# A change to a kernel

A Trainium2 kernel in raw Bass for eight cores. Each change is traced through the code before it is run; then its result is given, and at the end why.

## The inputs

From the reference program:

~~~python
D_MODEL = 1024
BATCH = 4
SEQ = 8192
DEPTH = 1
GRID_W = 64
CTX_LEN = 256
HEAD_DIM = 64
N_HEADS_DIFF = 8
N_HEADS_NA = 8
DIFF_QK_WIDTH = N_HEADS_DIFF * 2 * HEAD_DIM
DIFF_V_WIDTH = N_HEADS_DIFF * 2 * HEAD_DIM
NA_WIDTH = N_HEADS_NA * HEAD_DIM
IN_WIDTH = 2 * DIFF_QK_WIDTH + DIFF_V_WIDTH + 3 * NA_WIDTH + 2 * D_MODEL
NA_KH = 8
NA_KW = 16
Q_BLOCK = 128
ROPE_BASE = 10000.0
N_GROUPS = 4
EXPERTS_PER_GROUP = 8
N_EXPERTS = N_GROUPS * EXPERTS_PER_GROUP
TOP_K_IN_GROUP = 2
EXPERT_HIDDEN = 512
NORM_EPS = 1e-6
kernel_name = "hybrid_diffattn_natten_hmoe_block"
def setup_inputs(seed: int = 0) -> dict:
    key = jax.random.key(seed)
    ks = jax.random.split(key, 32)
    f32 = jnp.float32
    L, D = DEPTH, D_MODEL
    def nrm(k, shape, scale):
        return jax.random.normal(k, shape, f32) * scale
    def gain(k, shape):
        return 1.0 + 0.02 * jax.random.normal(k, shape, f32)
    return {
        "x": nrm(ks[0], (BATCH, SEQ, D), 1.0),
        "c": nrm(ks[1], (BATCH, D), 1.0),
        "ctx": nrm(ks[2], (BATCH, CTX_LEN, D), 1.0),
        "c_ctx": nrm(ks[3], (D,), 1.0),
        "w_ada": nrm(ks[4], (L, D, 6 * D), 0.5 * D ** -0.5),
        "b_ada": nrm(ks[5], (L, 6 * D), 0.02),
        "norm1_w": gain(ks[6], (L, D)),
        "norm2_w": gain(ks[7], (L, D)),
        "w_in": nrm(ks[8], (L, D, IN_WIDTH), D ** -0.5),
        "q_norm_a": gain(ks[9], (L, HEAD_DIM)),
        "k_norm_a": gain(ks[10], (L, HEAD_DIM)),
        "lambda_q1": nrm(ks[11], (L, HEAD_DIM), 0.1),
        "lambda_k1": nrm(ks[12], (L, HEAD_DIM), 0.1),
        "lambda_q2": nrm(ks[13], (L, HEAD_DIM), 0.1),
        "lambda_k2": nrm(ks[14], (L, HEAD_DIM), 0.1),
        "subln_a": gain(ks[15], (L, 2 * HEAD_DIM)),
        "q_norm_b": gain(ks[16], (L, HEAD_DIM)),
        "k_norm_b": gain(ks[17], (L, HEAD_DIM)),
        "na_rel_bias": nrm(ks[18], (L, N_HEADS_NA, 2 * NA_KH - 1, 2 * NA_KW - 1), 0.1),
        "w_branch_a": nrm(ks[19], (L, DIFF_V_WIDTH, D), DIFF_V_WIDTH ** -0.5),
        "w_branch_b": nrm(ks[20], (L, NA_WIDTH, D), NA_WIDTH ** -0.5),
        "w_out": nrm(ks[21], (L, D, D), D ** -0.5),
        "w_router_group": nrm(ks[22], (L, D, N_GROUPS), D ** -0.5),
        "b_router_group": nrm(ks[23], (L, N_GROUPS), 0.01),
        "w_router_expert": nrm(ks[24], (L, N_GROUPS, D, EXPERTS_PER_GROUP), D ** -0.5),
        "b_router_expert": nrm(ks[25], (L, N_GROUPS, EXPERTS_PER_GROUP), 0.01),
        "w_expert_gate": nrm(ks[26], (L, N_EXPERTS, D, EXPERT_HIDDEN), D ** -0.5),
        "w_expert_up": nrm(ks[27], (L, N_EXPERTS, D, EXPERT_HIDDEN), D ** -0.5),
        "w_expert_down": nrm(ks[28], (L, N_EXPERTS, EXPERT_HIDDEN, D), EXPERT_HIDDEN ** -0.5),
    }
~~~

## The kernel

This version passes the check below. Parts that the changes do not touch are left out, as marked.

~~~python
import contextlib
import numpy as np
import concourse.bass as bass
import concourse.mybir as mybir
from concourse.bass_utils import run_bass_kernel_spmd
F32 = mybir.dt.float32
BF16 = mybir.dt.bfloat16
I32 = mybir.dt.int32
AF = mybir.ActivationFunctionType
ALU = mybir.AluOpType
AX = mybir.AxisListType
D = 1024
# ... lines 13 to 22 left out
class Buf:
    __slots__ = ("name", "lw", "rd")
    def __init__(self, name=""):
        self.name = name
        self.lw = None
        self.rd = []
class Prog:
# ... lines 30 to 39 left out
        self.waited = {e: {} for e in self.ENGS}
# ... lines 41 to 43 left out
    def _mksem(self, name):
        self.nsem += 1
        return self.stack.enter_context(self.nc.semaphore(f"{name}_{self.nsem}"))
# ... lines 47 to 49 left out
    def init_dma_pool(self, n, n_sw=8):
        for _ in range(n):
            self.dma_pool.append([self._mksem("dma"), 0])
        self.sw_pool = [[self._mksem("swdma"), 0] for _ in range(n_sw)]
# ... lines 54 to 62 left out
    def _wait(self, eng, h):
        if h is None:
            return
        sem, val, _ = h
# ... lines 67 to 92 left out
    def op(self, eng, fn, reads=(), writes=(), extra=(), inc=True):
        self._deps(eng, reads, writes, extra)
        self.ninstr += 1
        if not inc:
            self.q[eng].append(lambda e, fn=fn: fn(e))
            return None
        if self.cnt[eng] >= SEM_LIMIT:
            self._newsem(eng)
        self.cnt[eng] += 1
        sem = self.cur[eng]
        h = (sem, self.cnt[eng], eng)
        self.q[eng].append(lambda e, fn=fn, sem=sem: fn(e).then_inc(sem, 1))
        self._commit(h, reads, writes)
        return h
    def dma(self, eng, out, in_, reads=(), writes=(), extra=(), **kw):
        self._deps(eng, reads, writes, extra)
        slot = self._dma_slot(eng)
        if slot[1] > 0:
            self._wait(eng, (slot[0], slot[1], "dma"))
        if slot[1] >= SEM_LIMIT * 16:
            slot[0] = self._mksem("dma")
            slot[1] = 0
        sem = slot[0]
        slot[1] += 16
        h = (sem, slot[1], "dma")
        self.q[eng].append(lambda e, out=out, in_=in_, sem=sem, kw=kw:
                           e.dma_start(out=out, in_=in_, **kw).then_inc(sem, 16))
        self.ninstr += 1
        self._commit(h, reads, writes)
        return h
    def idma(self, fn, reads=(), writes=(), eng="pool"):
# ... lines 124 to 128 left out
            slot[0] = self._mksem("dma")
# ... lines 130 to 132 left out
        h = (sem, slot[1], "dma")
# ... lines 134 to 141 left out
    def flush(self):
        self.wait_all_dma("sync")
        with self.nc.Block() as block:
            m = {"sync": block.sync, "act": block.scalar, "pool": block.gpsimd,
                 "pe": block.tensor, "dve": block.vector}
            for e in self.ENGS:
                fns = self.q[e]
                if not fns:
                    continue
                def body(engine, fns=fns):
                    for f in fns:
                        f(engine)
                m[e](body)
        self.q = {e: [] for e in self.ENGS}
class Ctx:
    pass
def build(debug=(), upto=99, opts=None):
    opts = opts or {}
    nc = bass.Bass("TRN2", target_bir_lowering=False)
    K = Ctx()
    K.nc = nc
    def din(name, shape, dt=F32):
        return nc.dram_tensor(name, list(shape), dt, kind="ExternalInput").ap()
    def dscr(name, shape, dt):
        kind = "ExternalOutput" if name in debug else "Internal"
        return nc.dram_tensor(name, list(shape), dt, kind=kind).ap()
    I = {}
# ... lines 169 to 174 left out
    I["b_ada"] = din("b_ada", [1, 6 * D])
    I["norm1_w"] = din("norm1_w", [1, D])
    I["norm2_w"] = din("norm2_w", [1, D])
    I["w_in"] = din("w_in", [D, INW])
    for n in ("q_norm_a", "k_norm_a", "lambda_q1", "lambda_k1", "lambda_q2", "lambda_k2", "q_norm_b", "k_norm_b"):
        I[n] = din(n, [1, 64])
    I["subln_a"] = din("subln_a", [1, 128])
    I["nabias"] = din("nabias", [2, 8, 8, 128, 512])
    I["w_branch_a"] = din("w_branch_a", [D, D])
    I["w_branch_b"] = din("w_branch_b", [512, D])
    I["w_out"] = din("w_out", [D, D])
# ... lines 186 to 191 left out
    S = {}
    S["M"] = dscr("M", [2, 6 * D], F32)
    S["QTA"] = dscr("QTA", [8, 128, NOWN], BF16)
    S["KTA"] = dscr("KTA", [8, 128, NKA], BF16)
    S["VA"] = dscr("VA", [NKA, 1024], BF16)
    S["QTB"] = dscr("QTB", [4, 128, NOWN], BF16)
# ... lines 198 to 203 stand in the diff
    S["HX2"] = dscr("HX2", [NOWN, D], BF16)
    S["Y"] = dscr("Y", [NSLOT * 128, D], F32)
    S["WG16"] = dscr("WG16", [32 * 128, 8 * 512], BF16)
    S["WU16"] = dscr("WU16", [32 * 128, 8 * 512], BF16)
    S["WD16"] = dscr("WD16", [32 * 128, 4 * D], BF16)
    K.I, K.S, K.out = I, S, out
    with contextlib.ExitStack() as gst:
        P = Prog(nc, gst)
        P.init_dma_pool(12)
        K.P = P
        K.ident = gst.enter_context(nc.sbuf_tensor("ident", [128, 128], F32))
        K.identb = gst.enter_context(nc.sbuf_tensor("identb", [128, 128], BF16))
        K.b_ident = Buf("ident")
        K.b_identb = Buf("identb")
# ... lines 218 to 220 left out
             reads=[K.b_ident], writes=[K.b_ident])
        P.op("pool", lambda e: e.tensor_copy(K.identb[:], K.ident[:]), reads=[K.b_ident], writes=[K.b_identb])
        K.ccT = gst.enter_context(nc.sbuf_tensor("ccT", [128, 8, 2], F32))
        K.b_ccT = Buf("ccT")
        phase1(K)
# ... lines 226 to 234 stand in the diff
def load_bcast(K, P, tile, dram_row, buf):
    return P.dma("sync", tile, dram_row.partition_broadcast(128), writes=[buf])
def phase1(K):
    nc, P, I, S = K.nc, K.P, K.I, K.S
    with contextlib.ExitStack() as st:
        sb = lambda n, s, d: st.enter_context(nc.sbuf_tensor(n, s, d))
        ps = lambda n, s, d: st.enter_context(nc.psum_tensor(n, s, d))
        NCH = 9
        NXT = 3
        Wb = sb("p1_W", [128, 8, NCH * 512], BF16)
        b_W = [[Buf() for _ in range(8)] for _ in range(NCH)]
        winv = I["w_in"].rearrange("(kc p) n -> p kc n", p=128)
        def load_w(c):
            for kc in range(8):
                P.dma("pool", Wb[:, kc, c * 512:(c + 1) * 512], winv[:, kc, c * 512:(c + 1) * 512], writes=[b_W[c][kc]])
        xT = [sb(f"p1_xT{i}", [128, 8, 256], F32) for i in range(NXT)]
        b_xT = [Buf() for _ in range(NXT)]
# ... lines 252 to 254 left out
        b_xt = [Buf() for _ in range(3)]
# ... lines 256 to 259 left out
        b_rc, b_rs = [Buf() for _ in range(3)], [Buf() for _ in range(3)]
# ... lines 261 to 271 left out
        b_sq = [Buf() for _ in range(3)]
# ... lines 273 to 279 left out
        b_ra, b_rb, b_na, b_tn, b_ss8, b_r8 = [[Buf() for _ in range(NU)] for _ in range(6)]
        vg = [sb(f"p1_vg{i}", [128, 512], BF16) for i in range(6)]
        b_vg = [Buf() for _ in range(6)]
# ... lines 283 to 289 left out
        NPC = 5
        pc = [ps(f"p1_pc{i}", [128, 512], F32) for i in range(NPC)]
        b_pc = [Buf() for _ in range(NPC)]
        pRB = ps("p1_pRB", [128, 512], F32)
        b_pRB = Buf()
        pTb = [ps(f"p1_pTb{i}", [128, 8, 128], BF16) for i in range(2)]
        b_pTb = [Buf(), Buf()]
        cnt = {"pc": 0, "pTb": 0, "sq": 0, "vg": 0, "u": 0}
        groups = [(18 + j, "B") for j in range(14)] + [(32, "C")] + [(16, "B1"), (17, "B1")] + [(j, "A") for j in range(16)]
        NG = len(groups)
        chunks_of = {"B": [2, 3, 4, 5], "B1": [2, 3, 7, 4, 5, 8], "C": [2, 3, 7, 4, 5, 8], "A": [2, 3, 7, 4, 5, 8, 0, 1, 6]}
# ... lines 301 to 327 left out
        for h in range(2):
            P.dma("sync", bad[h], I["b_ada"][:, h * D:(h + 1) * D].partition_broadcast(2), writes=[b_bad[h]])
# ... lines 330 to 343 left out
        wav = I["w_ada"].rearrange("(kc p) n -> p kc n", p=128)
# ... lines 345 to 353 left out
        for kc in range(8):
# ... lines 355 to 357 left out
        for c in range(8):
            pi = c % NPC
# ... lines 360 to 422 left out
        def chunk(i, c):
# ... lines 424 to 427 left out
            pi = cnt["pc"] % NPC
# ... lines 429 to 470 left out
        def fin1(i, u):
            k = units[(i, u)]
            n = 16 if groups[i // 2][1] == "B" else 24
            P.op("dve", lambda e: e.tensor_scalar(out=ss8[k][:, 0:n], in0=ss8[k][:, 0:n], scalar1=1.0 / 64, scalar2=EPS,
                                                  op0=ALU.mult, op1=ALU.add), reads=[b_ss8[k]], writes=[b_ss8[k]])
            P.op("pool", lambda e: e.tensor_tensor(out=r8[k][:, 0:n], in0=ss8[k][:, 0:n], in1=nhalf[:, 0:n], op=ALU.pow),
                 reads=[b_ss8[k], b_c], writes=[b_r8[k]])
        def fin2(i, u):
            k = units[(i, u)]
            n = 16 if groups[i // 2][1] == "B" else 24
            t3 = tn[k][:].rearrange("p (a b) -> p a b", b=64)
            P.op("dve", lambda e: e.tensor_tensor(out=ra[k][:], in0=ra[k][:], in1=rb[k][:], op=ALU.add), reads=[b_ra[k], b_rb[k]], writes=[b_ra[k]])
# ... lines 483 to 487 left out
        def fin3(i, u):
# ... lines 489 to 492 left out
            for (nt, off, stg, b_stg) in ([(8, 0, stA[u][d], b_stA[u][d])] + ([] if kind == "B" else [(4, 8, stB[u][d], b_stB[u][d])])):
                qi = cnt["pTb"] % 2
                cnt["pTb"] += 1
                for jj in range(nt):
                    P.op("pe", lambda e, jj=jj, off=off, qi=qi: e.transpose(pTb[qi][:, jj, :], tn[k][:, (off + jj) * 128:(off + jj + 1) * 128], K.identb[:]),
                         reads=[b_tn[k], K.b_identb], writes=[b_pTb[qi]], inc=(jj == nt - 1))
                P.op("act", lambda e, nt=nt, qi=qi, stg=stg: e.copy(out=stg[:, :, t * 128:(t + 1) * 128], in_=pTb[qi][:, 0:nt, :]),
                     reads=[b_pTb[qi]], writes=[b_stg])
            if t == 1:
# ... lines 502 to 504 left out
                if kind != "B":
# ... lines 506 to 521 left out
        for g in range(NG):
# ... lines 523 to 526 left out
            for t in range(2):
                i = 2 * g + t
                for x, c in enumerate(ch):
# ... lines 530 to 536 left out
                    lastk = 3 if kind == "B" else 7
# ... lines 538 to 547 left out
def phase2(K, heads=range(8), qblocks=range(8), precast=True):
    nc, P, I, S = K.nc, K.P, K.I, K.S
    NKT = NKA // 128
    with contextlib.ExitStack() as st:
        sb = lambda n, s, d: st.enter_context(nc.sbuf_tensor(n, s, d))
        ps = lambda n, s, d: st.enter_context(nc.psum_tensor(n, s, d))
# ... lines 554 to 556 left out
        b_KT, b_QT, b_V = [Buf(), Buf()], [Buf(), Buf()], [Buf(), Buf()]
        for i in range(2):
            P.op("pool", lambda e, i=i: e.memset(V[i][:, :, 128:130], 1.0), writes=[b_V[i]])
        lv = sb("p2_lv", [128, 4, 64], F32)
        b_lv = Buf()
        for i, n in enumerate(("lambda_q1", "lambda_k1", "lambda_q2", "lambda_k2")):
# ... lines 563 to 569 left out
        P.op("dve", lambda e: e.tensor_reduce(out=lsum[:], in_=lprod[:], axis=AX.X, op=ALU.add), reads=[b_lam], writes=[b_lam])
        P.op("act", lambda e: e.activation(out=lsum[:], in_=lsum[:], func=AF.Exp), reads=[b_lam], writes=[b_lam])
        P.op("dve", lambda e: e.tensor_tensor(out=lam[:], in0=lsum[:, 0:1], in1=lsum[:, 1:2], op=ALU.subtract), reads=[b_lam], writes=[b_lam])
        P.op("dve", lambda e: e.tensor_scalar(out=lam[:], in0=lam[:], scalar1=LAM_INIT, scalar2=None, op0=ALU.add), reads=[b_lam], writes=[b_lam])
# ... lines 574 to 576 left out
        P.op("dve", lambda e: e.tensor_scalar(out=gsub[:], in0=gsub[:], scalar1=1.0 - LAM_INIT, scalar2=None, op0=ALU.mult),
             reads=[b_gsub], writes=[b_gsub])
        nhalf = sb("p2_nhalf", [128, 1], F32)
        b_nhalf = Buf()
        P.op("pool", lambda e: e.memset(nhalf[:], -0.5), writes=[b_nhalf])
# ... lines 582 to 588 stand in the diff
        pt = [sb(f"p2_pt{i}", [128, 1024], BF16) for i in range(NPT)]
        b_pt = [Buf() for _ in range(NPT)]
        def acc(j):
            return pO[j // 3][:, (j % 3) * 129:(j % 3) * 129 + 129]
        osb = [sb(f"p2_osb{i}", [128, 8, 129], F32) for i in range(2)]
        b_osb = [Buf(), Buf()]
# ... lines 595 to 609 left out
        def load_head(h, par):
            P.dma("sync", KT[par][:], S["KTA"][h], writes=[b_KT[par]])
            P.dma("sync", QT[par][:], S["QTA"][h], writes=[b_QT[par]])
            vv = S["VA"][:, h * 128:(h + 1) * 128].rearrange("(kt p) d -> p kt d", p=128)
            for k0 in range(0, NKT, 22):
                P.dma("sync", V[par][:, k0:k0 + 22, 0:128], vv[:, k0:k0 + 22, :], writes=[b_V[par]])
        heads = list(heads)
        qblocks = list(qblocks)
        its = [(hi, h, qb, kt) for hi, h in enumerate(heads) for qb in qblocks for kt in range(NKT)]
        def emit_S(n):
            if n >= len(its):
                return
            hi, h, qb, kt = its[n]
            par = hi % 2
            sp = n % 2
            P.op("pe", lambda e: e.matmul(pS[sp][:, 0:512], lhsT=KT[par][0:64, kt * 128:(kt + 1) * 128],
                                          rhs=QT[par][0:64, qb * 512:(qb + 1) * 512], start=True, stop=True, tile_position=(0, 0)),
                 reads=[b_KT[par], b_QT[par]], writes=[b_pS[sp]], inc=False)
            P.op("pe", lambda e: e.matmul(pS[sp][:, 512:1024], lhsT=KT[par][64:128, kt * 128:(kt + 1) * 128],
                                          rhs=QT[par][64:128, qb * 512:(qb + 1) * 512], start=True, stop=True, tile_position=(64, 0)),
# ... lines 630 to 638 stand in the diff
            P.op("dve", lambda e: e.tensor_tensor(out=o2s[:], in0=ob3[:, 4:8, 0:128], in1=rz[:, 4:8].unsqueeze(2).to_broadcast([128, 4, 128]), op=ALU.mult),
                 reads=[b_osb[oi], b_rz], writes=[b_f])
            P.op("dve", lambda e: e.tensor_tensor(out=o1s[:], in0=ob3[:, 0:4, 0:128], in1=rz[:, 0:4].unsqueeze(2).to_broadcast([128, 4, 128]), op=ALU.mult),
                 reads=[b_osb[oi], b_rz], writes=[b_f])
            P.op("dve", lambda e: e.tensor_tensor(out=o1s[:], in0=o1s[:], in1=o2s[:], op=ALU.subtract), reads=[b_f], writes=[b_f])
            P.op("dve", lambda e: e.tensor_tensor(out=osq[:], in0=o1s[:], in1=o1s[:], op=ALU.mult), reads=[b_f], writes=[b_f])
            P.op("dve", lambda e: e.tensor_reduce(out=oss[:], in_=osq[:], axis=AX.X, op=ALU.add), reads=[b_f], writes=[b_oss])
            P.op("dve", lambda e: e.tensor_scalar(out=oss[:], in0=oss[:], scalar1=1.0 / 128, scalar2=EPS, op0=ALU.mult, op1=ALU.add),
# ... lines 647 to 650 left out
            P.op("dve", lambda e: e.tensor_tensor(out=onb[oi][:], in0=o1s[:], in1=gsub[:].unsqueeze(1).to_broadcast([128, 4, 128]), op=ALU.mult),
                 reads=[b_f, b_gsub], writes=[b_on[oi]])
        def fin_part2(h, qb, oi):
            for qi in range(4):
                P.op("pe", lambda e, qi=qi: e.transpose(pTr[:, qi, :], onb[oi][:, qi, :], K.identb[:]),
                     reads=[b_on[oi], K.b_identb], writes=[b_pTr], inc=(qi == 3))
# ... lines 657 to 668 stand in the diff
                nch, dst = 4, S["WD16"]
            else:
                v = (I["w_expert_gate"] if m == "g" else I["w_expert_up"])[e].rearrange("(c p) n -> p c n", p=128)
                t3 = cst[m][par][:].rearrange("p (a b) -> p a b", b=512)
                nch, dst = 8, (S["WG16"] if m == "g" else S["WU16"])
# ... lines 674 to 698 stand in the diff
        fin = 0
        pending = None
        ucast = 0
        for n, (hi, h, qb, kt) in enumerate(its):
            par = hi % 2
            if qb == qblocks[0] and kt == 0 and hi + 1 < len(heads):
                load_head(heads[hi + 1], (hi + 1) % 2)
            sp = n % 2
            pi = n % NPT
            P.op("act", lambda e, sp=sp, pi=pi: e.activation(out=pt[pi][:], in_=pS[sp][:], func=AF.Exp, scale=0.125),
                 reads=[b_pS[sp]], writes=[b_pt[pi]])
            emit_S(n + 2)
            for j in range(8):
                half, qi = j // 4, j % 4
# ... lines 713 to 722 stand in the diff
                emit_cast(ucast)
                ucast += 1
            if kt == NKT - 1:
                if pending is not None:
                    fin_part2(*pending)
                oi = fin % 2
                fin += 1
                fin_part1(oi)
                pending = (h, qb, oi)
        if pending is not None:
            fin_part2(*pending)
# ... lines 734 to 737 left out
def phase3(K, pairs=range(4), slots=range(8)):
    nc, P, I, S = K.nc, K.P, K.I, K.S
    NKT = NKB // 128
    with contextlib.ExitStack() as st:
        sb = lambda n, s, d: st.enter_context(nc.sbuf_tensor(n, s, d))
        ps = lambda n, s, d: st.enter_context(nc.psum_tensor(n, s, d))
# ... lines 744 to 747 left out
        b_V2 = [[Buf(), Buf()] for _ in range(2)]
# ... lines 749 to 753 left out
        b_bstg = [Buf() for _ in range(8)]
        pairs = list(pairs)
        bunits = [(v, t, hh) for v in range(2) for t in range(8) for hh in range(2)]
        def load_pair(pi_):
# ... lines 758 to 760 left out
            vv = S["VB"][:, j * 128:(j + 1) * 128].rearrange("(kt p) (hh d) -> p kt hh d", p=128, hh=2)
# ... lines 762 to 776 left out
        pS = [ps(f"p3_pS{i}", [128, 1024], F32) for i in range(2)]
        b_pS = [Buf(), Buf()]
        pO = [ps(f"p3_pO{i}", [128, 512], F32) for i in range(2)]
        b_pO = Buf()
        pTr = ps("p3_pTr", [128, 8, 128], BF16)
        b_pTr = Buf()
        NPT = 3
        et = [sb(f"p3_et{i}", [128, 1024], BF16) for i in range(NPT)]
        b_et = [Buf() for _ in range(NPT)]
        pm = [sb(f"p3_pm{i}", [128, 1024], BF16) for i in range(NPT)]
        b_pm = [Buf() for _ in range(NPT)]
# ... lines 788 to 793 left out
        def acc(hh, qi):
            return pO[hh][:, qi * 65:qi * 65 + 65]
# ... lines 796 to 804 left out
        b_osb = [Buf(), Buf()]
# ... lines 806 to 810 left out
        def emit_S(m):
# ... lines 812 to 818 left out
            P.op("pe", lambda e: e.matmul(pS[sp][:, 0:512], lhsT=KT[0:64, kti * 128:(kti + 1) * 128],
                                          rhs=QT[0:64, s * 512:(s + 1) * 512], start=True, stop=True, tile_position=(0, 0)),
                 reads=[b_KT2[pp], b_QT2[pp]], writes=[b_pS[sp]], inc=False)
# ... lines 822 to 824 left out
        def fin_part1(oi):
            for hh in range(2):
                P.op("dve", lambda e, hh=hh: e.tensor_copy(osb[oi][:, hh, :], pO[hh][:, 0:260]), reads=[b_pO], writes=[b_osb[oi]])
            o4 = osb[oi][:].rearrange("p h (q c) -> p (h q) c", c=65)
            P.op("dve", lambda e: e.reciprocal(out=rz[:].unsqueeze(2), in_=o4[:, :, 64:65]), reads=[b_osb[oi]], writes=[b_rz])
            for hh in range(2):
                P.op("dve", lambda e, hh=hh: e.tensor_tensor(out=onb[oi][:, :, hh * 64:(hh + 1) * 64], in0=o4[:, hh * 4:(hh + 1) * 4, 0:64],
                                                             in1=rz[:, hh * 4:(hh + 1) * 4].unsqueeze(2).to_broadcast([128, 4, 64]), op=ALU.mult),
                     reads=[b_osb[oi], b_rz], writes=[b_on[oi]])
        def fin_part2(j, s, oi):
            for qi in range(4):
                P.op("pe", lambda e, qi=qi: e.transpose(pTr[:, qi, :], onb[oi][:, qi, :], K.identb[:]),
                     reads=[b_on[oi], K.b_identb], writes=[b_pTr], inc=(qi == 3))
            P.op("dve", lambda e: e.tensor_copy(oT[oi][:].rearrange("p (a b) -> p a b", b=128), pTr[:, 0:4, :]),
                 reads=[b_pTr], writes=[b_oT[oi]])
            P.dma("sync", S["OBT"][j][:, s * 512:(s + 1) * 512], oT[oi][:], reads=[b_oT[oi]])
        emit_S(0)
        emit_S(1)
        pending = None
        gd = ge = 8
        for m, (pi_, si, idx) in enumerate(its3):
# ... lines 846 to 848 left out
            if idx == 0:
                if si == 0:
# ... lines 851 to 857 left out
                    gd = ge = 0 if nxt is not None else 8
                    if nxt is not None:
                        load_pair(nxt)
                if nxt is not None:
# ... lines 862 to 869 left out
            sp, pi = m % 2, m % NPT
            P.op("act", lambda e, sp=sp, pi=pi: e.activation(out=et[pi][:], in_=pS[sp][:], func=AF.Exp, scale=0.125),
                 reads=[b_pS[sp]], writes=[b_et[pi]])
            emit_S(m + 2)
            if idx < 8:
                P.op("dve", lambda e, pi=pi, v=v, idx=idx, EB=EB: e.tensor_tensor(out=pm[pi][:], in0=et[pi][:],
                                                                                  in1=EB[:, v, idx, :, :].rearrange("p a b -> p (a b)"), op=ALU.mult),
                     reads=[b_et[pi], b_EB2[pp]], writes=[b_pm[pi]])
                src_t, b_src = pm[pi], b_pm[pi]
            else:
                src_t, b_src = et[pi], b_et[pi]
            for hh in range(2):
                for qi in range(4):
                    P.op("pe", lambda e, hh=hh, qi=qi, src_t=src_t, kti=kti, idx=idx, V=V: e.matmul(
                        acc(hh, qi), lhsT=src_t[:, hh * 512 + qi * 128: hh * 512 + (qi + 1) * 128], rhs=V[:, kti, hh, 0:65],
                        start=(idx == 0 and qi == 0), stop=(idx == 9), skip_group_check=True),
                         reads=[b_src] + b_V2[pp], writes=[b_pO], inc=(hh == 1 and qi == 3))
            if idx == 4 and pending is not None:
                fin_part2(*pending)
                pending = None
            if idx == 9:
                if pending is not None:
                    fin_part2(*pending)
                oi = fin % 2
                fin += 1
                fin_part1(oi)
                pending = (j, s, oi)
        if pending is not None:
            fin_part2(*pending)
        P.wait_all_dma("sync")
# ... lines 900 to 939 stand in the diff
        def load_blk(b):
# ... lines 941 to 955 stand in the diff
        ga1 = sb("p4_ga1", [128, D], F32)
        g2 = sb("p4_g2", [128, D], F32)
        sh2 = sb("p4_sh2", [128, D], F32)
        brt = sb("p4_brt", [128, 36], F32)
        b_ga1, b_g2, b_sh2, b_brt, b_c = Buf(), Buf(), Buf(), Buf(), Buf()
        xm = [sb(f"p4_xm{i}", [128, D], F32) for i in range(2)]
        b_xm = [Buf(), Buf()]
        load_bcast(K, P, ga1[:], S["M"][0:1, 2048:3072], b_ga1)
        load_bcast(K, P, sh2[:], S["M"][0:1, 3072:4096], b_sh2)
        load_bcast(K, P, g2[:], S["M"][0:1, 4096:5120], b_g2)
        load_bcast(K, P, xm[0][:], I["norm2_w"], b_xm[0])
        load_bcast(K, P, brt[:], I["b_router"], b_brt)
        P.op("dve", lambda e: e.scalar_tensor_tensor(out=g2[:], in0=g2[:], scalar=1.0, in1=xm[0][:], op0=ALU.add, op1=ALU.mult),
# ... lines 969 to 977 stand in the diff
        yT = [sb(f"p4_yT{i}", [128, 8, 512], BF16) for i in range(2)]
        b_yT = [Buf(), Buf()]
        junk = sb("p4_junk", [128, D], BF16)
        b_junk = Buf()
        ss = [sb(f"p4_ss{i}", [128, 1], F32) for i in range(2)]
# ... lines 983 to 987 left out
        b_hTf = Buf()
        hb = [sb(f"p4_hb{i}", [128, D], BF16) for i in range(2)]
        b_hb = [Buf(), Buf()]
        lgT = sb("p4_lgT", [36, 256], F32)
# ... lines 992 to 1019 stand in the diff
            yd = b % 2
            u0 = t * 128
            for c in range(2):
                for kc in range(8):
                    P.op("pe", lambda e, c=c, kc=kc: e.matmul(pC[:, c * 512:(c + 1) * 512], lhsT=yT[yd][:, kc, q * 128:(q + 1) * 128],
                                                             rhs=Wo[:, kc, c * 512:(c + 1) * 512], start=(kc == 0), stop=(kc == 7)),
                         reads=[b_yT[yd], b_Wo[kc]], writes=[b_pC], inc=(kc == 7 and c == 1))
            P.op("dve", lambda e: e.tensor_tensor(out=xm[d][:], in0=pC[:], in1=ga1[:], op=ALU.mult), reads=[b_pC, b_ga1], writes=[b_xm[d]])
            P.op("dve", lambda e: e.tensor_tensor(out=xm[d][:], in0=xm[d][:], in1=xt[t % 3][:], op=ALU.add), reads=[b_xm[d], b_xt[t % 3]], writes=[b_xm[d]])
# ... lines 1029 to 1031 left out
            P.op("dve", lambda e: e.tensor_scalar(out=ss[d][:], in0=ss[d][:], scalar1=1.0 / D, scalar2=EPS, op0=ALU.mult, op1=ALU.add),
                 reads=[b_ss[d]], writes=[b_ss[d]])
            P.op("pool", lambda e: e.tensor_tensor(out=rstd[d][:], in0=ss[d][:], in1=nhalf[:], op=ALU.pow), reads=[b_ss[d], b_c], writes=[b_rstd[d]])
        def part2b(t):
# ... lines 1036 to 1039 left out
            P.op("dve", lambda e: e.tensor_tensor(out=hx2[d][:], in0=hx2[d][:], in1=sh2[:], op=ALU.add), reads=[b_hx2[d], b_sh2], writes=[b_hx2[d]])
            P.op("act", lambda e: e.copy(out=hb[d][:], in_=hx2[d][:]), reads=[b_hx2[d]], writes=[b_hb[d]])
            P.dma("sync", S["HX2"][u0:u0 + 128, :], hb[d][:], reads=[b_hb[d]])
        def part3(t):
            d, h = t % 2, t % 2
            pXv = pX[:].rearrange("p (a b) -> p a b", b=128)
            for kc in range(8):
                P.op("pe", lambda e, kc=kc: e.transpose(pXv[:, kc, :], hx2[d][:, kc * 128:(kc + 1) * 128], K.ident[:]),
                     reads=[b_hx2[d], K.b_ident], writes=[b_pX], inc=(kc == 7))
            P.op("act", lambda e: e.copy(out=hTf[:, :, h * 128:(h + 1) * 128], in_=pXv), reads=[b_pX], writes=[b_hTf])
        def part4(t):
            for kc in range(8):
                P.op("pe", lambda e, kc=kc: e.matmul(pB[0:36, 0:256], lhsT=Wr[:, kc, :], rhs=hTf[:, kc, :], start=(kc == 0), stop=(kc == 7)),
                     reads=[b_hTf, b_Wr], writes=[b_pB], inc=(kc == 7))
            P.op("act", lambda e: e.copy(out=lgT[:], in_=pB[0:36, 0:256]), reads=[b_pB], writes=[b_lgT])
        def part5(t):
            for q in range(2):
                P.op("pe", lambda e, q=q: e.transpose(pB[:, q * 36:q * 36 + 36], lgT[:, q * 128:(q + 1) * 128], K.ident[0:36, 0:36]),
                     reads=[b_lgT, K.b_ident], writes=[b_pB], inc=(q == 1))
            P.op("dve", lambda e: e.tensor_tensor(out=LG[:, t - 1:t + 1, :], in0=pB[:, 0:72].rearrange("p (q c) -> p q c", q=2),
                                                  in1=brt[:].unsqueeze(1).to_broadcast([128, 2, 36]), op=ALU.add),
                 reads=[b_pB, b_brt], writes=[b_LG])
# ... lines 1062 to 1075 left out
        for b in range(NBK):
# ... lines 1077 to 1084 left out
        for q in range(4):
            t = (NBK - 1) * 4 + q
# ... lines 1087 to 1112 left out
        def first_max(src, m, key, keyc, n, mask):
            V(lambda e: e.tensor_reduce(out=m, in_=src, axis=AX.X, op=ALU.max))
            V(lambda e: e.tensor_tensor(out=key, in0=src, in1=m.unsqueeze(2).to_broadcast([128, 32, n]), op=ALU.is_equal))
# ... lines 1116 to 1122 left out
        V(lambda e: e.tensor_tensor(out=el.rearrange("p t (g x) -> p t g x", x=8), in0=LG[:, :, 4:36].rearrange("p t (g x) -> p t g x", x=8),
                                    in1=gq[:].unsqueeze(3).to_broadcast([128, 32, 4, 8]), op=ALU.add))
        first_max(el, m1[:], ky, ek[:], 32, RT[:, :, 0:32])
# ... lines 1126 to 1135 left out
def phase4s(K):
    nc, P, I, S = K.nc, K.P, K.I, K.S
    RT, b_RT = K.RT, K.b_RT
    IOA = bass.IndirectOffsetOnAxis
    with contextlib.ExitStack() as st:
        sb = lambda n, s, d: st.enter_context(nc.sbuf_tensor(n, s, d))
        ps = lambda n, s, d: st.enter_context(nc.psum_tensor(n, s, d))
# ... lines 1143 to 1192 left out
        cs = [sb(f"r_cs{i}", [128, 32, 32], F32) for i in range(2)]
# ... lines 1194 to 1280 left out
        NH = 16
# ... lines 1282 to 1287 left out
        for h in range(4):
            d = h % 2
            hs = slice(h * NH, (h + 1) * NH)
            j0 = (h * NH) % 32
# ... lines 1292 to 1328 left out
        py = [ptflat, pwflat]
# ... lines 1330 to 1423 left out
def _na_bias_tables(rel_bias, half):
    pad = np.concatenate([rel_bias.reshape(8, -1), np.full((8, 1), NEG, np.float32)], axis=1)
    out = np.empty((2, 8, 8, 128, 512), np.float32)
    for v, slot in enumerate((0, 3)):
# ... lines 1428 to 1434 left out
        kc = np.arange(64)[None, :, None, None]
        qw = np.arange(64)[None, None, None, :]
        r0 = np.clip(qg - 4, 0, 120)
        c0 = np.clip(qw - 8, 0, 48)
# ... lines 1439 to 1473 left out
def kernel(**inputs):
    nc, _ = build()
# ... lines 1476 to 1486 left out
~~~

## The check

Each version is built for the chip and then run in the instruction-level simulator with its race detector on. The run must end, and the outputs must be finite and agree with the reference within bounds. A version can fail by a data race, a semaphore race, a deadlock, NaN or inf, wrong values, a read of memory that it has not written, or a refusal by the build. The simulator fills memory that was never written with NaN and refuses most reads of bytes that still belong to an earlier tile.

## Change 1, to the kernel above

~~~diff
--- before.py
+++ after.py
@@ -198,6 +198,7 @@
     S["KTB"] = dscr("KTB", [4, 128, NKB], BF16)
     S["VB"] = dscr("VB", [NKB, 512], BF16)
     S["HXT"] = dscr("HXT", [16, 128, 2048], BF16)
+    S["GT"] = dscr("GT", [8, 8, 128, 2, 512], F32)
     S["OAT"] = dscr("OAT", [8, 128, NOWN], BF16)
     S["OBT"] = dscr("OBT", [4, 128, NOWN], BF16)
     S["XMID"] = dscr("XMID", [NOWN, D], F32)
@@ -226,9 +227,11 @@
         P.flush()
         phase2(K)
         P.flush()
-        phase3(K)
-        P.flush()
-        phase4(K)
+        with contextlib.ExitStack() as wst:
+            merge_weights(K, wst)
+            phase3(K)
+            P.flush()
+            phase4(K, wst)
         P.flush()
         K.ninstr = P.ninstr
     return nc, K
@@ -582,7 +585,7 @@
         pS = [ps(f"p2_pS{i}", [128, 1024], F32) for i in range(2)]
         b_pS = [Buf(), Buf()]
         pO = [ps(f"p2_pO{i}", [128, 512], F32) for i in range(3)]
-        b_pO = Buf()
+        b_pO = [Buf() for _ in range(3)]
         pTr = ps("p2_pTr", [128, 8, 128], BF16)
         b_pTr = Buf()
         NPT = 3
@@ -630,9 +633,9 @@
                  reads=[b_KT[par], b_QT[par]], writes=[b_pS[sp]])
         def fin_part1(oi):
             ob3 = osb[oi]
-            P.op("dve", lambda e: e.tensor_copy(ob3[:, 0:3, :], pO[0][:, 0:387].rearrange("p (a b) -> p a b", b=129)), reads=[b_pO], writes=[b_osb[oi]])
-            P.op("dve", lambda e: e.tensor_copy(ob3[:, 3:6, :], pO[1][:, 0:387].rearrange("p (a b) -> p a b", b=129)), reads=[b_pO], writes=[b_osb[oi]])
-            P.op("dve", lambda e: e.tensor_copy(ob3[:, 6:8, :], pO[2][:, 0:258].rearrange("p (a b) -> p a b", b=129)), reads=[b_pO], writes=[b_osb[oi]])
+            for bk, (j0, j1) in enumerate(((0, 3), (3, 6), (6, 8))):
+                P.op("dve", lambda e, bk=bk, j0=j0, j1=j1: e.tensor_copy(ob3[:, j0:j1, :], pO[bk][:, 0:(j1 - j0) * 129].rearrange("p (a b) -> p a b", b=129)),
+                     reads=[b_pO[bk]], writes=[b_osb[oi]])
             P.op("dve", lambda e: e.reciprocal(out=rz[:].unsqueeze(2), in_=ob3[:, :, 128:129]), reads=[b_osb[oi]], writes=[b_rz])
             P.op("dve", lambda e: e.tensor_scalar(out=rz[:, 4:8], in0=rz[:, 4:8], scalar1=lam[:, 0:1], scalar2=None, op0=ALU.mult),
                  reads=[b_rz, b_lam], writes=[b_rz])
@@ -657,12 +660,12 @@
             P.op("dve", lambda e: e.tensor_copy(oT[oi][:].rearrange("p (a b) -> p a b", b=128), pTr[:, 0:4, :]),
                  reads=[b_pTr], writes=[b_oT[oi]])
             P.dma("sync", S["OAT"][h][:, qb * 512:(qb + 1) * 512], oT[oi][:], reads=[b_oT[oi]])
-        cst = {m: [sb(f"p2_cst_{m}{i}", [128, 4096], BF16) for i in range(2)] for m in "gud"}
-        b_cst = {m: [[Buf() for _ in range(8)] for _ in range(2)] for m in "gud"}
+        cst = {m: [sb(f"p2_cst_{m}{i}", [128, 4096], BF16) for i in range(1)] for m in "gud"}
+        b_cst = {m: [[Buf() for _ in range(8)] for _ in range(1)] for m in "gud"}
         units = [(e, m) for e in range(32) for m in "gud"] if precast else []
         def emit_cast(u):
             e, m = units[u]
-            par = e % 2
+            par = 0
             if m == "d":
                 v = I["w_expert_down"][e].rearrange("(c p) n -> p c n", p=128)
                 t3 = cst[m][par][:].rearrange("p (a b) -> p a b", b=D)
@@ -674,25 +677,69 @@
             for c in range(nch):
                 P.dma("pool", t3[:, c, :], v[:, c, :], writes=[b_cst[m][par][c]])
             P.dma("sync", dst[e * 128:(e + 1) * 128, :], cst[m][par][:], reads=b_cst[m][par][0:nch])
-        wa2 = [sb(f"p2_wa{i}", [128, 8, 256], F32) for i in range(2)]
-        bad2 = [sb(f"p2_bad{i}", [2, 256], F32) for i in range(2)]
-        mo2 = [sb(f"p2_mo{i}", [2, 256], F32) for i in range(2)]
+        wa2 = [sb(f"p2_wa{i}", [128, 8, 128], F32) for i in range(2)]
+        bad2 = [sb(f"p2_bad{i}", [2, 128], F32) for i in range(2)]
+        mo2 = [sb(f"p2_mo{i}", [2, 128], F32) for i in range(2)]
         b_wa2, b_bad2, b_mo2 = [Buf(), Buf()], [Buf(), Buf()], [Buf(), Buf()]
         wav = I["w_ada"].rearrange("(kc p) n -> p kc n", p=128)
         pM = pTr[:].rearrange("p a b -> p (a b)").bitcast(F32)
         def ada_step(c, kt):
-            d, c0 = c % 2, 2048 + c * 256
+            d, c0 = c % 2, 2048 + c * 128
             if kt == 2:
-                P.dma("sync", wa2[d][:], wav[:, :, c0:c0 + 256], writes=[b_wa2[d]])
-                P.dma("sync", bad2[d][:], I["b_ada"][:, c0:c0 + 256].partition_broadcast(2), writes=[b_bad2[d]])
-            if 30 <= kt < 46 and kt % 2 == 0:
-                kc = (kt - 30) // 2
-                P.op("pe", lambda e: e.matmul(pM[0:2, 0:256], lhsT=K.ccT[:, kc, :], rhs=wa2[d][:, kc, :], start=(kc == 0), stop=(kc == 7)),
-                     reads=[K.b_ccT, b_wa2[d]], writes=[b_pTr])
-            if kt == 48:
-                P.op("dve", lambda e: e.tensor_tensor(out=mo2[d][:], in0=pM[0:2, 0:256], in1=bad2[d][:], op=ALU.add),
+                P.dma("sync", wa2[d][:], wav[:, :, c0:c0 + 128], writes=[b_wa2[d]])
+                P.dma("sync", bad2[d][:], I["b_ada"][:, c0:c0 + 128].partition_broadcast(2), writes=[b_bad2[d]])
+            if 49 <= kt < 65 and kt % 2 == 1:
+                kc = (kt - 49) // 2
+                P.op("pe", lambda e: e.matmul(pM[0:2, 0:128], lhsT=K.ccT[:, kc, :], rhs=wa2[d][:, kc, :], start=(kc == 0), stop=(kc == 7)),
+                     reads=[K.b_ccT, b_wa2[d]], writes=[b_pTr], inc=(kc == 7))
+            if kt == 64:
+                P.op("dve", lambda e: e.tensor_tensor(out=mo2[d][:], in0=pM[0:2, 0:128], in1=bad2[d][:], op=ALU.add),
                      reads=[b_pTr, b_bad2[d]], writes=[b_mo2[d]])
-                P.dma("sync", S["M"][:, c0:c0 + 256], mo2[d][:], reads=[b_mo2[d]])
+                P.dma("sync", S["M"][:, c0:c0 + 128], mo2[d][:], reads=[b_mo2[d]])
+        Wgt = sb("p2_Wgt", [128, 8, D], BF16)
+        b_Wgt = [Buf() for _ in range(8)]
+        ghx = [sb(f"p2_ghx{i}", [128, 2, 8, 256], BF16) for i in range(2)]
+        b_ghx = [Buf(), Buf()]
+        gout = [sb(f"p2_gout{i}", [128, 512], F32) for i in range(2)]
+        b_gout = [Buf(), Buf()]
+        winv = I["w_in"].rearrange("(kc p) n -> p kc n", p=128)
+        NGT = 128
+        def gate_load(blk):
+            if blk >= 16:
+                return
+            for q in range(2):
+                P.dma("sync", ghx[blk % 2][:, q, :, :].rearrange("p k t -> p (k t)"), S["HXT"][2 * (blk % 8) + q], writes=[b_ghx[blk % 2]])
+        def gate_weights(gate):
+            for kc in range(8):
+                P.dma("pool", Wgt[:, kc, :], winv[:, kc, 4608 + gate * D:4608 + (gate + 1) * D], writes=[b_Wgt[kc]])
+        def gate_mm(u, kc):
+            blk, j = u // 8, u % 8
+            d = blk % 2
+            P.op("pe", lambda e: e.matmul(pM[:, 0:512].rearrange("p (q t) -> p q t", q=2), lhsT=Wgt[:, kc, j * 128:(j + 1) * 128], rhs=ghx[d][:, :, kc, :],
+                                          start=(kc == 0), stop=(kc == 7)),
+                 reads=[b_Wgt[kc], b_ghx[d]], writes=[b_pTr], inc=(kc == 7))
+        def gate_out(u):
+            blk, j = u // 8, u % 8
+            o = u % 2
+            P.op("dve", lambda e: e.tensor_copy(gout[o][:], pM[:, 0:512]), reads=[b_pTr], writes=[b_gout[o]])
+            P.dma("sync", S["GT"][blk % 8, j, :, blk // 8, :], gout[o][:], reads=[b_gout[o]])
+            if j == 7:
+                gate_load(blk + 2)
+            if u == NGT // 2 - 1:
+                gate_weights(1)
+        def gate_step(nb, kt, ada):
+            first, step, second = (15, 2, 32) if ada else (15, 3, 40)
+            for x, t0 in ((0, first), (1, second)):
+                u = 2 * nb + x
+                if u >= NGT:
+                    continue
+                if t0 <= kt < t0 + 8 * step and (kt - t0) % step == 0:
+                    gate_mm(u, (kt - t0) // step)
+                if kt == t0 + 7 * step + 1:
+                    gate_out(u)
+        gate_weights(0)
+        gate_load(0)
+        gate_load(1)
         load_head(heads[0], 0)
         emit_S(0)
         emit_S(1)
@@ -713,10 +760,12 @@
                 P.op("pe", lambda e, j=j, half=half, qi=qi, pi=pi, par=par, kt=kt: e.matmul(
                     acc(j), lhsT=pt[pi][:, half * 512 + qi * 128: half * 512 + (qi + 1) * 128], rhs=V[par][:, kt, 0:129],
                     start=(kt == 0 and j % 3 == 0), stop=(kt == NKT - 1), skip_group_check=True),
-                     reads=[b_pt[pi], b_V[par]], writes=[b_pO], inc=(j == 7))
-            if 1 <= hi * 8 + qb <= 16:
-                ada_step(hi * 8 + qb - 1, kt)
-            if kt == 20 and pending is not None:
+                     reads=[b_pt[pi], b_V[par]], writes=[b_pO[j // 3]], inc=(j in (2, 5, 7)))
+            nb = hi * len(qblocks) + qb
+            gate_step(nb, kt, 1 <= nb <= 32)
+            if 1 <= nb <= 32:
+                ada_step(nb - 1, kt)
+            if kt == 12 and pending is not None:
                 fin_part2(*pending)
                 pending = None
             if n % 43 == 5 and ucast < len(units):
@@ -900,40 +949,45 @@
 BIG = 1.0e4
 NLANE = 4
 LANE = NSLOT // NLANE
-def phase4(K):
-    nc = K.nc
-    with contextlib.ExitStack() as st:
-        K.RT = st.enter_context(nc.sbuf_tensor("r_RT", [128, 32, 66], F32))
-        K.b_RT = Buf("RT")
+def merge_weights(K, wst):
+    nc, P, I = K.nc, K.P, K.I
+    K.RT = wst.enter_context(nc.sbuf_tensor("r_RT", [128, 32, 66], F32))
+    K.b_RT = Buf("RT")
+    K.mst = contextlib.ExitStack()
+    sb = lambda n, s, d: K.mst.enter_context(nc.sbuf_tensor(n, s, d))
+    K.Wa = sb("p4_Wa", [128, 8, D], BF16)
+    K.Wbb = sb("p4_Wb", [128, 4, D], BF16)
+    K.Wo = sb("p4_Wo", [128, 8, D], BF16)
+    K.b_Wa, K.b_Wb, K.b_Wo = [[Buf() for _ in range(8)] for _ in range(3)]
+    for (W, b_W, v, nk) in ((K.Wa, K.b_Wa, I["w_branch_a"].rearrange("(kc p) n -> p kc n", p=128), 8),
+                            (K.Wbb, K.b_Wb, I["w_branch_b"].rearrange("(kc p) n -> p kc n", p=128), 4),
+                            (K.Wo, K.b_Wo, I["w_out"].rearrange("(kc p) n -> p kc n", p=128), 8)):
+        for kc in range(nk):
+            P.dma("pool", W[:, kc, :], v[:, kc, :], writes=[b_W[kc]])
+def phase4(K, wst):
+    with K.mst:
         phase4a(K)
         K.P.flush()
-        phase4s(K)
+    phase4s(K)
 def phase4a(K):
     nc, P, I, S = K.nc, K.P, K.I, K.S
     RT, b_RT = K.RT, K.b_RT
     with contextlib.ExitStack() as st:
         sb = lambda n, s, d: st.enter_context(nc.sbuf_tensor(n, s, d))
         ps = lambda n, s, d: st.enter_context(nc.psum_tensor(n, s, d))
-        Wga = sb("p4_Wga", [128, 8, D], BF16)
-        Wgb = sb("p4_Wgb", [128, 8, D], BF16)
-        Wa = sb("p4_Wa", [128, 8, D], BF16)
-        Wbb = sb("p4_Wb", [128, 4, D], BF16)
-        Wo = sb("p4_Wo", [128, 8, D], BF16)
+        Wa, Wbb, Wo, b_Wa, b_Wb, b_Wo = K.Wa, K.Wbb, K.Wo, K.b_Wa, K.b_Wb, K.b_Wo
         Wr = sb("p4_Wr", [128, 8, 36], F32)
-        b_Wga, b_Wgb, b_Wa, b_Wb, b_Wo = [[Buf() for _ in range(8)] for _ in range(5)]
         b_Wr = Buf()
-        winv = I["w_in"].rearrange("(kc p) n -> p kc n", p=128)
-        for (W, b_W, v, nk) in ((Wga, b_Wga, winv[:, :, 4608:5632], 8), (Wgb, b_Wgb, winv[:, :, 5632:6656], 8),
-                                (Wa, b_Wa, I["w_branch_a"].rearrange("(kc p) n -> p kc n", p=128), 8),
-                                (Wbb, b_Wb, I["w_branch_b"].rearrange("(kc p) n -> p kc n", p=128), 4),
-                                (Wo, b_Wo, I["w_out"].rearrange("(kc p) n -> p kc n", p=128), 8)):
-            for kc in range(nk):
-                P.dma("pool", W[:, kc, :], v[:, kc, :], writes=[b_W[kc]])
         NBK = 8
-        hxb_ = [sb(f"p4_hx{i}", [128, 2, 8, 256], BF16) for i in range(2)]
+        NGB = 6
+        gt = [sb(f"p4_gt{i}", [128, 2, 512], F32) for i in range(NGB)]
+        b_gt = [Buf() for _ in range(NGB)]
+        def load_gt(m):
+            if m >= 8 * NBK:
+                return
+            P.dma("sync", gt[m % NGB][:], S["GT"][m // 8, m % 8], writes=[b_gt[m % NGB]])
         oaT = [sb(f"p4_oaT{i}", [128, 8, 512], BF16) for i in range(2)]
         obT = [sb(f"p4_obT{i}", [128, 4, 512], BF16) for i in range(2)]
-        b_hx = [[Buf(), Buf()] for _ in range(2)]
         b_oa, b_ob = [Buf(), Buf()], [Buf(), Buf()]
         xt = [sb(f"p4_xt{i}", [128, D], F32) for i in range(3)]
         b_xt = [Buf() for _ in range(3)]
@@ -941,15 +995,16 @@
             if b >= NBK:
                 return
             d = b % 2
-            for q in range(2):
-                P.dma("sync", hxb_[d][:, q, :, :].rearrange("p k t -> p (k t)"), S["HXT"][2 * b + q], writes=[b_hx[d][q]])
             P.dma("sync", oaT[d][:], S["OAT"][:, :, b * 512:(b + 1) * 512].rearrange("h p t -> p h t"), writes=[b_oa[d]])
             P.dma("sync", obT[d][:], S["OBT"][:, :, b * 512:(b + 1) * 512].rearrange("h p t -> p h t"), writes=[b_ob[d]])
         def load_x(t):
             if t >= 32:
                 return
             P.dma("sync", xt[t % 3][:], I["xall"][t * 128:(t + 1) * 128, :], writes=[b_xt[t % 3]])
+        load_gt(0)
         load_blk(0)
+        for m in range(1, NGB - 1):
+            load_gt(m)
         load_x(0)
         load_x(1)
         P.dma("sync", Wr[:], I["w_router"].rearrange("(kc p) n -> p kc n", p=128), writes=[b_Wr])
@@ -969,9 +1024,8 @@
              reads=[b_g2, b_xm[0]], writes=[b_g2])
         nhalf = sb("p4_nhalf", [128, 1], F32)
         P.op("pool", lambda e: e.memset(nhalf[:], -0.5), writes=[b_c])
-        sga = [sb(f"p4_sga{i}", [128, 512], BF16) for i in range(2)]
-        sgb = [sb(f"p4_sgb{i}", [128, 512], BF16) for i in range(2)]
-        b_sga, b_sgb = [Buf(), Buf()], [Buf(), Buf()]
+        sgab = [sb(f"p4_sgab{i}", [128, 2, 512], BF16) for i in range(2)]
+        b_sgab = [Buf(), Buf()]
         t1 = sb("p4_t1", [128, 512], F32)
         t2 = sb("p4_t2", [128, 512], F32)
         b_t1, b_t2 = Buf(), Buf()
@@ -992,28 +1046,26 @@
         b_lgT = Buf()
         LG = sb("p4_LG", [128, 32, 36], F32)
         b_LG = Buf()
-        pGa, pGb, pA, pB = [ps(f"p4_p{n}", [128, 512], F32) for n in ("Ga", "Gb", "A", "B")]
-        b_pGa, b_pGb, b_pA, b_pB = Buf(), Buf(), Buf(), Buf()
+        pAs, pBs = [[ps(f"p4_p{n}{i}", [128, 512], F32) for i in range(2)] for n in "AB"]
+        b_pAs, b_pBs = [Buf(), Buf()], [Buf(), Buf()]
+        pB, b_pB = pBs[1], b_pBs[1]
         pC = ps("p4_pC", [128, D], F32)
         pX = ps("p4_pX", [128, D], F32)
         b_pC, b_pX = Buf(), Buf()
         def part1(b, j):
             d, s = b % 2, j % 2
             cs = slice(j * 128, (j + 1) * 128)
-            for (pt_, b_p, W, b_W) in ((pGa, b_pGa, Wga, b_Wga), (pGb, b_pGb, Wgb, b_Wgb)):
-                for kc in range(8):
-                    P.op("pe", lambda e, kc=kc, pt_=pt_, W=W: e.matmul(pt_[:].rearrange("p (q t) -> p q t", q=2), lhsT=W[:, kc, cs], rhs=hxb_[d][:, :, kc, :],
-                                                                      start=(kc == 0), stop=(kc == 7)),
-                         reads=[b_hx[d][0], b_hx[d][1], b_W[kc]], writes=[b_p], inc=(kc == 7))
-            for (pt_, b_p, W, b_W, src, b_s, nk) in ((pA, b_pA, Wa, b_Wa, oaT[d], b_oa[d], 8), (pB, b_pB, Wbb, b_Wb, obT[d], b_ob[d], 4)):
+            m = b * 8 + j
+            load_gt(m + NGB - 1)
+            P.op("act", lambda e: e.activation(out=sgab[s][:], in_=gt[m % NGB][:], func=AF.Sigmoid), reads=[b_gt[m % NGB]], writes=[b_sgab[s]])
+            pA, b_pA, pBj, b_pBj = pAs[s], b_pAs[s], pBs[s], b_pBs[s]
+            for (pt_, b_p, W, b_W, src, b_s, nk) in ((pA, b_pA, Wa, b_Wa, oaT[d], b_oa[d], 8), (pBj, b_pBj, Wbb, b_Wb, obT[d], b_ob[d], 4)):
                 for kc in range(nk):
                     P.op("pe", lambda e, kc=kc, pt_=pt_, W=W, src=src, nk=nk: e.matmul(pt_[:], lhsT=W[:, kc, cs], rhs=src[:, kc, :],
                                                                                       start=(kc == 0), stop=(kc == nk - 1)),
                          reads=[b_s, b_W[kc]], writes=[b_p], inc=(kc == nk - 1))
-            P.op("act", lambda e: e.activation(out=sga[s][:], in_=pGa[:], func=AF.Sigmoid), reads=[b_pGa], writes=[b_sga[s]])
-            P.op("act", lambda e: e.activation(out=sgb[s][:], in_=pGb[:], func=AF.Sigmoid), reads=[b_pGb], writes=[b_sgb[s]])
-            P.op("dve", lambda e: e.tensor_tensor(out=t1[:], in0=pA[:], in1=sga[s][:], op=ALU.mult), reads=[b_pA, b_sga[s]], writes=[b_t1])
-            P.op("dve", lambda e: e.tensor_tensor(out=t2[:], in0=pB[:], in1=sgb[s][:], op=ALU.mult), reads=[b_pB, b_sgb[s]], writes=[b_t2])
+            P.op("dve", lambda e: e.tensor_tensor(out=t1[:], in0=pA[:], in1=sgab[s][:, 0, :], op=ALU.mult), reads=[b_pA, b_sgab[s]], writes=[b_t1])
+            P.op("dve", lambda e: e.tensor_tensor(out=t2[:], in0=pBj[:], in1=sgab[s][:, 1, :], op=ALU.mult), reads=[b_pBj, b_sgab[s]], writes=[b_t2])
             P.op("dve", lambda e: e.tensor_tensor(out=yT[d][:, j, :], in0=t1[:], in1=t2[:], op=ALU.add), reads=[b_t1, b_t2], writes=[b_yT[d]])
         def part2(t):
             b, q, d = t // 4, t % 4, t % 2
~~~

### Trace

1. Hunks in order.
- `S["GT"]` adds DRAM [8, 8, 128, 2, 512] fp32.
- `build` opens `wst`, calls `merge_weights` before `phase3`, and passes `wst` to `phase4`.
- Phase 2: `b_pO` becomes three Bufs, one per bank, and the copies in `fin_part1` follow.
- `cst` goes from two buffers to one per kind, with `par = 0`.
- `ada_step` moves to 128 columns over 32 blocks, at new `kt` positions, with `inc` only at kc 7.
- New `Wgt`, `ghx`, `gout`, `gate_load`, `gate_weights`, `gate_mm`, `gate_out` and `gate_step` use the bank of `pTr` through `pM`.
- Main loop: `inc=(j in (2, 5, 7))`; `fin_part2` moves from kt 20 to kt 12.
- Phase 4a: weights come from `K`, the gate matmuls are removed, `gt` (6 slots) is loaded from `GT`, and `sgab` and PSUM pairs `pAs`/`pBs` are added.

2. `b_pO` split. Outputs j 0-2, 3-5 and 6-7 lie in banks `pO[0..2]`. At kt 0 the starts are j = 0, 3, 6, so each clears its own bank once and the later columns of the bank find clear bits. `j=0` is `inc=False`, but `_deps` runs first, so it waits for the DVE read of `b_pO[0]`. The handles at j = 2, 5, 7 record `pt[pi]` and `V[par]` as read; matmuls complete in program order per the Trainium skill's TensorE page, so j 7 covers all of them. Closed.

3. Schedule on the `pTr` bank. `V` is loaded by `range(0, NKT, 22)`, and 8192 + 256 keys give NKT = 66, so kt is 0..65. With ada: group 0 has kt 15, 17, ..., 29, out at 30; group 1 has kt 32..46, out at 47; ada has kt 49..63, add at 64. Without ada: 15..36, out 37; 40..61, out 62. `fin_part2` is at 12. Do two groups overlap in the bank? No. Each next group begins with `writes=[b_pTr]` after a DVE read has been recorded on `b_pTr`, and `start=(kc == 0)` resets the bits. Closed.

4. Coverage. `nb` runs 0..63 and u = 2nb + x covers 0..127; blk = u // 8 is 0..15. `S["GT"][blk % 8, j, :, blk // 8, :]` is filled once per index. Ada: c = 0..31 and c0 = 2048 + 128c ends at 6144. Columns 2048 to 6143 of `M` are written before phase 4. The casts: unit 95 falls at n = 43·95 + 5 = 4090, below 4224. Closed.

5. `ada_step` with `inc=(kc == 7)`. All eight matmuls read one Buf, `b_wa2[d]`, so the handle at kc 7 records the read for the whole tile. The reload two blocks later waits on it. `ghx[d]` is also one Buf: the kc 7 handle records `b_ghx[d]`, and `gate_load(blk + 2)` at j = 7 waits for it. Closed.

6. `Wgt` is different. The Bufs are `b_Wgt = [Buf() for _ in range(8)]`, one per kc. The reader is `reads=[b_Wgt[kc], b_ghx[d]], writes=[b_pTr], inc=(kc == 7)`. In `op`, `if not inc:` appends the instruction and does `return None` before `self._commit(h, reads, writes)`. The commit for kc 7 is given only `b_Wgt[7]` and `b_ghx[d]`. Therefore reads of `b_Wgt[0]` to `b_Wgt[6]` are not recorded by any printed line. This matters only if the slices are rewritten.

7. They are: `if u == NGT // 2 - 1: gate_weights(1)`, that is u = 63. It belongs to nb = 31, x = 1, and its out is at kt 47, n = 31·66 + 47 = 2093. `gate_weights(1)` queues eight pool DMAs, kc 0 first, with `writes=[b_Wgt[kc]]`. For kc 0..6 the Buf holds only `lw`, the DMA of `gate_weights(0)`. The only wait that knows the PE is on kc 7, and it stands behind the first seven issues.

8. Does anything else on the pool queue order these DMAs after the PE? Casts: the last one before n = 2093 is at 43·48 + 5 = 2069, unit 48, kind "g". Its writes wait for the store of unit 45, queued on sync at 43·45 + 5 = 1940. The sync queue up to 1940 waits only on results of nb 29 and earlier. Units 46 and 47 give no later bound through their predecessors 43 and 44.

9. Next possible order: the pow step in `fin_part1` probably runs on pool, in the left-out lines 647 to 650. At best that ties the pool queue to the end of nb 30, n = 2045. So u ≤ 61 would be ordered. Units u = 62 (nb 31, kt 15..29) and u = 63 (kt 32..46) come later, and no pool instruction printed between n = 2046 and 2093 waits for them. Pool DMA slots wait for earlier DMAs of the slot, not for the PE.

10. Does the DVE copy of u = 63 order it? `gate_out` queues the copy on DVE and the store on sync. Calling `gate_weights(1)` after them in Python places nothing on the pool queue. The slices kc 0..6 can thus be overwritten while u = 62 and u = 63 still read them. The pool can reach the DMAs early in nb 31, tens of kt before the readers, so bytes of gate 1 may also enter gate 0 results. The write and the PE reads are unordered in SBUF.

11. Is the convention elsewhere safe? `b_Wo[kc]`, `b_Wa` and `b_Wb` use the same `inc` form, but after their load nothing writes those tiles again, so no record is needed. `Wgt` is the one per-kc tile that is loaded twice. Lines 67 to 92, with `_deps` and `_commit`, are left out; the printed `op` shows no commit for a read without `inc`.

12. Remaining places. Single `cst`: each refill waits for the store that reads `b_cst[m][0][0:nch]`, and a DMA always commits. `merge_weights`: `K.mst` is opened after `RT` on `wst` and closed after the flush of phase 4a, in stack order; phase 3's own stack closes inside it. Phase 2 space: 24576 + 8192 bytes freed (plus the small ada tiles) against 16384 + 16384 + 4096 added, about 4 KiB growth. Phase 3 grows by 49408 bytes per partition, but its tiles are partly left out, so that total cannot be formed.

13. Phase 4a. Slot (m + 5) % 6 was last read by the sigmoid of m - 1, recorded on `b_gt`; the preloads are m = 0..4. PSUM: 4 banks for `pAs`/`pBs`, 2 for `pC`, 2 for `pX`, in all 8. `pB` is `pBs[1]` with the same Buf, so parts 4 and 5 are ordered with odd j. The sigmoid reads SBUF fp32 and writes bf16, which is legal for ScalarE. Closed.

14. Weighing: the rewrite of `Wgt[:, 0..6, :]` lacks a wait on the matmuls of u = 62 and 63 whatever the timing. The race detector should meet it in phase 2, before any comparison of the possibly mixed gate values. The less certain point is phase 3 space, which no printed total settles. The forecast is a data race on `p2_Wgt` between the pool DMAs of `gate_weights(1)` and the PE.

Verdict before the run: it fails with a data race (chance of passing: 9 in 100).

### Result

The version failed with a data race.

~~~text
RaceCondition: Single-core race (core 0)
READ(p2_Wgt) without proper synchronization with prior op WRITE(p2_Wgt) that updates swdma_17 to 832, but this READ only waited on swdma_17 >= 784. The prior op is SDMA packets on SWDGE queue 0 (qPoolDynamic) engines 0,1,2,3,4,5,6,7,8,9,10,11,12,13,14,15 (#408 on engine 0).
Prior Instruction I-28108 :  PL DMACopy out=[dt.bfloat16@p2_Wgt_set:[[8192, 128], [1, 1024]]] in=[dt.float32@w_in_set+5632:[[6656, 128], [1, 1024]]] queue=qPoolDynamic mode=Copy oob_is_err=True cce_op=AluOpType.bypass single_packet=False ant_dge_precooked=False  update:S[swdma_17]+=16
Current Instruction I-52738 :  PE Matmult out=[dt.float32@p2_pTr_set:[[512, 128], [1, 512]]] in=[dt.bfloat16@p2_ghx1_set:[[4096, 128], [2048, 2], [1, 256]], dt.bfloat16@p2_Wgt_set+768:[[8192, 128], [1, 128]]] start_tensor_calc=True stop_tensor_calc=False tile_size=(128, 128) tile_position=(0, 0) 
~~~

## Trying a fix

Steps 6, 7 and 9 found it: PE Matmult I-52738, `p2_Wgt_set+768` with `ghx1`, is u = 62, kc 0; Pool DMA I-28108, `w_in_set+5632`, is kc 0 of `gate_weights(1)`, raising `swdma_17` to 832. A repair must record every slice's read at the incrementing kc 7.

~~~diff
--- before.py
+++ after.py
@@ -718,5 +718,5 @@
             P.op("pe", lambda e: e.matmul(pM[:, 0:512].rearrange("p (q t) -> p q t", q=2), lhsT=Wgt[:, kc, j * 128:(j + 1) * 128], rhs=ghx[d][:, :, kc, :],
                                           start=(kc == 0), stop=(kc == 7)),
-                 reads=[b_Wgt[kc], b_ghx[d]], writes=[b_pTr], inc=(kc == 7))
+                 reads=(b_Wgt if kc == 7 else [b_Wgt[kc]]) + [b_ghx[d]], writes=[b_pTr], inc=(kc == 7))
         def gate_out(u):
             blk, j = u // 8, u % 8
~~~

The kc 7 handle now stands as a read of all eight slices, and matmuls complete in order, so each DMA of `gate_weights(1)` waits for u = 63. That group is queued by kt 46, before the DMAs at kt 47, so no wait cycle arises. No space or semaphore count changes, and the build already fitted. The remaining risk is a fault in phases 3 or 4a, or in left-out lines, that the race hid; the printed lines show none. Chance of passing: 88 in 100.

The patched version passed the check.

The run confirms that the recorded reads close the race and that no second fault stood behind it; the patched version was not run on a chip. The patch cures the fault, and all of the change stays. The DMAs of gate 1 for kc 0 to 6 now wait for the matmuls of u = 63, as the one for kc 7 already did; the overlap given up is the race itself. "A repair must record every slice's read at the incrementing kc 7" is too strict: `inc=True` on every kc would record them too.

## Why change 1 failed

The rule that decides the case comes from the code: in `op`, a read is recorded only when the instruction increments, and only for the Bufs that this instruction lists. Before the change, the gate weights had a tile each, `Wga` and `Wgb`, filled once in phase 4a, so no write came after the unrecorded reads. On a chip nothing orders the pool DMAs of kc 0 to 6 after the PE reads of u = 62 and 63 either, so gate 0 products could take gate 1 weights (not run).

The trace in hindsight. The cause was reached correctly: steps 6 and 7 decided it, and step 10 foresaw the order in the message, with "bytes of gate 1 may also enter gate 0 results". Step 12 is false in "about 4 KiB growth". Freed are 24576 + 8192 + 2048 bytes (the last from `bad2` and `mo2`) and added are 36864, so phase 2 grows by 2048 bytes. Step 10 is too wide where it says that calling `gate_weights(1)` "places nothing on the pool queue": the call places eight DMAs there, as step 7 says, and what is missing is a wait on the copy or the matmuls of u = 63. Step 9 guessed at the left-out pow step, and step 6 rested partly on the unprinted `_deps` and `_commit`. The open space doubt of phase 3 was settled by the first run already, since that version was built before it raced; the patched version, which changes no tile, passed. The other recomputed numbers agree, among them n = 2093, unit 48 at 2069 and 49408 bytes.

To carry over. When a tracker commits reads only for instructions that increment, and a change reloads a tile kept in per-slice Bufs, check that every slice that the group read is listed by an incrementing instruction on the reading engine at or after that read.
